# A change to a kernel

A Trainium2 kernel in raw Bass for eight cores. Each change is traced through the code before it is run; then its result is given, and at the end why.

## The inputs

From the reference program:

~~~python
D_MODEL = 1024
BATCH = 1
SEQ = 512
DEPTH = 1
CHUNK = 64
Q_BLOCK = 128
HEAD_DIM = 64
N_HEADS_FOX = D_MODEL // (2 * HEAD_DIM)
N_HEADS_DIFF = D_MODEL // (2 * HEAD_DIM)
FOX_WIDTH = N_HEADS_FOX * HEAD_DIM
DIFF_WIDTH = N_HEADS_DIFF * HEAD_DIM
MIX_WIDTH = FOX_WIDTH + DIFF_WIDTH
DIFF_HALF = HEAD_DIM // 2
IN_PROJ_WIDTH = 3 * FOX_WIDTH + N_HEADS_FOX + 3 * DIFF_WIDTH
REL_BUCKETS = 32
REL_MAX_DIST = 128
PLE_DIM = 256
PEER_HEADS = 8
PEER_N_KEYS = 128
PEER_N_EXPERTS = PEER_N_KEYS * PEER_N_KEYS
PEER_KEY_DIM = 256
PEER_TOPK = 16
PEER_TOKEN_BLOCK = 128
EPS = 1e-6
NEG_INF = -1e30
kernel_name = "fox_diffattn_peer_hybrid_layer"
_drawn_inputs = setup_inputs
def setup_inputs(seed: int = 0) -> dict:
    key = jax.random.key(seed)
    ks = jax.random.split(key, 32)
    nrm = lambda k, shape, scale: jax.random.normal(k, shape, jnp.float32) * scale
    gain = lambda k, shape: 1.0 + 0.1 * jax.random.normal(k, shape, jnp.float32)
    return {
        "x": nrm(ks[0], (BATCH, SEQ, D_MODEL), 1.0),
        "p": nrm(ks[1], (DEPTH, BATCH, SEQ, PLE_DIM), 1.0),
        "mix_norm": gain(ks[2], (DEPTH, D_MODEL)),
        "w_in": nrm(ks[3], (DEPTH, D_MODEL, IN_PROJ_WIDTH), D_MODEL ** -0.5),
        "b_f": 3.0 + 0.5 * jax.random.normal(ks[4], (DEPTH, N_HEADS_FOX), jnp.float32),
        "fox_q_gain": gain(ks[5], (DEPTH, HEAD_DIM)),
        "fox_k_gain": gain(ks[6], (DEPTH, HEAD_DIM)),
        "diff_q_gain": gain(ks[7], (DEPTH, DIFF_HALF)),
        "diff_k_gain": gain(ks[8], (DEPTH, DIFF_HALF)),
        "lambda_q1": nrm(ks[9], (DEPTH, DIFF_HALF), 0.1),
        "lambda_k1": nrm(ks[10], (DEPTH, DIFF_HALF), 0.1),
        "lambda_q2": nrm(ks[11], (DEPTH, DIFF_HALF), 0.1),
        "lambda_k2": nrm(ks[12], (DEPTH, DIFF_HALF), 0.1),
        "diff_sub_gain": gain(ks[13], (DEPTH, HEAD_DIM)),
        "rel_bias_table": nrm(ks[14], (REL_BUCKETS, N_HEADS_DIFF), 0.5),
        "w_out": nrm(ks[15], (DEPTH, MIX_WIDTH, D_MODEL), MIX_WIDTH ** -0.5),
        "peer_norm": gain(ks[16], (DEPTH, D_MODEL)),
        "peer_w_query": nrm(ks[17], (DEPTH, D_MODEL, PEER_HEADS * PEER_KEY_DIM), D_MODEL ** -0.5),
        "peer_sub_keys": nrm(ks[18], (DEPTH, PEER_HEADS, 2, PEER_N_KEYS, PEER_KEY_DIM // 2),
                             (PEER_KEY_DIM // 2) ** -0.5),
        "peer_expert_in": nrm(ks[19], (DEPTH, PEER_N_EXPERTS, D_MODEL), D_MODEL ** -0.5),
        "peer_expert_out": nrm(ks[20], (DEPTH, PEER_N_EXPERTS, D_MODEL), 0.5),
        "ple_norm": gain(ks[21], (DEPTH, D_MODEL)),
        "ple_w_gate": nrm(ks[22], (DEPTH, D_MODEL, D_MODEL), D_MODEL ** -0.5),
        "ple_w_proj": nrm(ks[23], (DEPTH, PLE_DIM, D_MODEL), PLE_DIM ** -0.5),
    }
def setup_inputs(seed=0):
    import zlib
    import numpy as np
    out = dict(_drawn_inputs(seed))
    spreads = {}
    factors = {'lambda_q2': 3.573, 'ple_norm': 3.442}
    for name, (base, spread) in spreads.items():
        noise = np.random.default_rng([zlib.crc32(name.encode()), seed]).standard_normal(out[name].shape)
        drawn = base * np.exp(spread * noise) if base else spread * noise
        out[name] = __import__('jax').numpy.asarray(drawn.astype(out[name].dtype))
    for name, factor in factors.items():
        out[name] = (out[name] * factor).astype(out[name].dtype)
    return out
~~~

## The kernel

This version passes the check below. Parts that the changes do not touch are left out, as marked.

~~~python
from contextlib import ExitStack
import numpy as np
import concourse.bass as bass
from concourse import mybir
ALU = mybir.AluOpType
ACT = mybir.ActivationFunctionType
AX_X = mybir.AxisListType.X
F32 = mybir.dt.float32
F32R = mybir.dt.float32r
U32 = mybir.dt.uint32
CORES = 8
P = 128
SEQ = 512
HALF_SEQ = SEQ // 2
D = 1024
OWN = SEQ // CORES
HALF_D = D // 2
GROUPS = 2
GROUP = OWN // GROUPS
QUARTERS = P // GROUP
QUARTER_D = D // QUARTERS
TILES = SEQ // P
OWN_TILE = TILES
CHUNKS = D // P
# ... lines 25 to 27 left out
PAIRS = HEADS // 2
FOURS = HEADS // QUARTERS
# ... lines 30 to 39 left out
STEPS = HEADS // 2
ROUNDS = HEADS // QUARTERS
# ... lines 42 to 49 stand in the diff
LAMBDA_INIT = 0.2
K_UNIT = TILES
VF_UNIT = TILES + 2 * PAIRS
UNITS = VF_UNIT + TILES
EARLY_UNITS = VF_UNIT + TILES // 2
BLOCKS = 16
K_BLOCK, VF_BLOCK = 4, 12
RAW_RING, SPLIT_RING = 3, 5
# ... lines 58 to 60 left out
GROUP_TILES = PAIRS + FOURS
S_TILES = GROUPS * GROUP_TILES
IDENT, MEAN64, SAME, IDENT2, IOTA = 0, 128, 256, 384, 448
CONST_COLS = 464
def slot(b):
    return (b - VF_BLOCK) % SPLIT_RING
def units_of_block(b):
    if b < K_BLOCK:
        return TILES - 1
    return K_UNIT + b - K_BLOCK if b < VF_BLOCK else UNITS - 1
def blocks_of_unit(u):
    if u < K_UNIT:
        return range(0, K_BLOCK)
    return [u] if u < VF_UNIT else range(VF_BLOCK, BLOCKS)
def layer(nc, x, x_tok, x_own, consts, mean_cols, own_masks, head_rows, cols, mix_row, peer_rows, lambdas, b_f,
          bucket_hot, rel_table, w_blocks, w_forget, w_q, w_out, w_query, sub_keys, experts, w_gate, w_proj, p_t, out,
          rel_rows):
    with ExitStack() as whole:
# ... lines 79 to 82 left out
        def sb(name, shape, dtype=F32):
            size = int(np.prod(shape[1:])) * 4
            t = nc.alloc_sbuf_tensor_at(name, shape, dtype, offset=at[0])
            at[0] += (size + 31) // 32 * 32
            assert at[0] <= nc.sbuf_usable_end, (name, at[0] - nc.sbuf_usable_end)
            return t
# ... lines 89 to 91 left out
            def sb(self, name, shape, dtype=F32):
                size = int(np.prod(shape[1:])) * 4
                t = nc.alloc_sbuf_tensor_at(name, shape, dtype, offset=self.at)
                self.at += (size + 31) // 32 * 32
                assert self.at <= self.end, (name, self.at - self.end)
                return t
        banks = whole.enter_context(nc.psum_tensor("banks", [P, 8, 512], F32))
# ... lines 99 to 163 left out
        k_sq = sb("k_sq", [P, SEQ])
        k_lo = nc.alloc_sbuf_tensor_at("k_lo", [P, SEQ], F32R, offset=work_at)
        k_hi = sb("k_hi", [P, SEQ], F32R)
# ... lines 167 to 195 left out
        spread = sb("spread", [P, 2, GROUP])
        n_sb = sb("n_sb", [P, QUARTER_D])
        n2T = sb("n2T", [P, GROUPS, 2, P])
        junk = sb("junk", [P, QUARTER_D])
        end = at[0]
        early = Region(att_at, k_end)
        x_sb = early.sb("x_sb", [P, TILES, D])
        early = Region(vf_at, p_at)
        tok = early.sb("tok", [P, TILES + 1, D])
        early = Region(p_at, p_end)
        x_mine = early.sb("x_mine", [P, D])
# ... lines 207 to 218 left out
        mix_gain = early.sb("mix_gain", [1, D])
# ... lines 220 to 227 left out
        late = Region(fifth_at, late_nT_at)
        w_query_of = [late.sb(f"w_query{k}", [P, CHUNKS, 2, 2 * KEY_DIM]) for k in range(2)]
        x_dup0 = late.sb("x_dup0", [P, D])
        late = Region(split_at, split_end)
        w_query_of += [late.sb(f"w_query{k}", [P, CHUNKS, 2, 2 * KEY_DIM]) for k in range(2, STEPS)]
        late = Region(late_nT_at, nT_end)
        first_ring = late.sb("first_ring", [P, FIRST_RING, 2 * D])
# ... lines 235 to 241 stand in the diff
        p_sbT = late.sb("p_sbT", [P, 2, OWN])
        x_dup1 = late.sb("x_dup1", [P, D])
        ple = late.sb("ple", [P, GROUPS, QUARTER_D])
        gate = late.sb("gate", [P, GROUPS, QUARTER_D])
        res = late.sb("res", [P, GROUPS, QUARTER_D])
# ... lines 247 to 269 left out
        k_squared, k_low, k_mean = sem("k_squared"), sem("k_low"), sem("k_mean")
# ... lines 271 to 284 left out
        gathered = [sem(f"gathered{k}") for k in range(RING)]
        last_out = sem("last_out")
        z_ready, act_ready, spread_ready, summed = (sem("z_ready"), sem("act_ready"), sem("spread_ready"),
                                                    sem("summed"))
# ... lines 289 to 291 left out
        F_BANK, Q_BANK, QT_BANK, GAIN_BANKS, REL_BANKS = 0, 1, 7, (6, 7), (2, 3)
# ... lines 293 to 301 stand in the diff
        TURNED_ORDER = (0, 2, 4, 6, 1, 3, 5, 7)
        PICKS_FROM = (0, 1, 8) + tuple(range(TOPK, PICKS, TOPK))
        SMALL_LOADS = 8
        def group_of(s):
            return s // GROUP_TILES
        def pair_of(s):
            return s % GROUP_TILES if s % GROUP_TILES < PAIRS else None
        def four_of(s):
            return s % GROUP_TILES - PAIRS
# ... lines 311 to 314 left out
        def turned_width(s):
            return P if pair_of(s) is None else OWN
        def o_cols(g, first, last):
            at_col = g * HALF_SEQ
            return slice(at_col + first * GROUP, at_col + last * GROUP)
        def w_part(lo, b):
            four, fifth = ((w_hi4, w_hi5), (w_lo4, w_lo5))[lo]
            return four[:, slot(b), :] if slot(b) < SPLIT_RING - 1 else fifth[:]
        def turned_tokens(i, q):
            return banks[:, i % 2 * 2 + q, :].rearrange("p (c t) -> p c t", t=P)
        def of_tile(part, i, q):
            return nT[:, i // 2, part, q * CHUNKS // 2:(q + 1) * CHUNKS // 2, i % 2 * P:(i % 2 + 1) * P]
        def in_halves(row):
            return row.rearrange("p (a n) -> p a n", a=2)
        def quarter(r):
# ... lines 330 to 337 stand in the diff
        with nc.Block("layer") as block:
            @block.sync
            def _(sp):
                def load_block(b):
                    if b >= RAW_RING:
                        sp.wait_ge(lo_made, b - RAW_RING + 1)
                    sp.dma_start(w_raw[:, b % RAW_RING, :], w_blocks[b]).then_inc(raw_in[b % RAW_RING], 16)
# ... lines 345 to 348 left out
                sp.dma_start(x_sb[:, 0, HALF_D:D], x[0:P, HALF_D:D]).then_inc(x_in[0], 16)
                sp.dma_start(con[:, IDENT:IDENT + P], consts[:, IDENT:IDENT + P]).then_inc(ident_in, 16)
                load_block(0)
                load_block(1)
                load_tokens(1)
                load_block(2)
                load_block(3)
# ... lines 356 to 369 left out
                load_block(K_BLOCK)
# ... lines 371 to 373 left out
                for b in range(K_BLOCK + 1, K_BLOCK + 3):
                    load_block(b)
# ... lines 376 to 379 left out
                for r in range(QUARTERS):
                    sp.dma_start(peer_row[quarter(r)], peer_rows[r].partition_broadcast(GROUP)).then_inc(late_in, 16)
                sp.dma_start(h[:].rearrange("p g n -> p (g n)"), x_own).then_inc(late_in, 16)
                sp.wait_ge(rel_moved, 16)
                sp.wait_ge(turned, 2 * TILES)
# ... lines 385 to 395 stand in the diff
                        sp.wait_ge(hot_ready, 2)
                        sp.dma_start(sk[:].rearrange("p k s c n -> p (k s c n)"), sub_keys).then_inc(sk_in, 16)
                sp.wait_ge(lo_made, BLOCKS)
# ... lines 399 to 406 left out
                sp.wait_ge(o_done, S_TILES)
# ... lines 408 to 410 left out
                for g in range(GROUPS):
                    sp.wait_ge(added, g + 1)
                    sp.dma_start(out[:, g * QUARTER_D:(g + 1) * QUARTER_D], res[:, g]).then_inc(stored, 16)
                sp.wait_ge(stored, 16 * GROUPS)
            @block.gpsimd
            def _(pool):
# ... lines 417 to 423 left out
                def low_part(b):
                    pool.wait_ge(hi_made, b + 1)
                    if b >= SPLIT_RING:
                        pool.wait_ge(proj_done, units_of_block(b - SPLIT_RING) + 1)
                    nc.gpsimd.tensor_tensor(w_part(1, b), w_raw[:, b % RAW_RING, :], w_part(0, b).bitcast(F32),
                                            ALU.subtract).then_inc(lo_made, 1)
# ... lines 430 to 434 left out
                nc.gpsimd.tensor_copy(mean_hi[:].rearrange("p m q -> p (m q)"), means).then_inc(hot_ready, 1)
# ... lines 436 to 449 stand in the diff
                            pool.wait_ge(mask_in, 32)
                        nc.gpsimd.tensor_tensor(rel_bias[:, pair], rel_bias[:, pair], d_mask[:],
                                                ALU.add).then_inc(bias_ready, 1)
                for j in range(PICKS):
                    if j in PICKS_FROM:
# ... lines 455 to 470 stand in the diff
                                                                                     axis=0)).then_inc(done, 16)
            @block.tensor
            def _(pe):
# ... lines 474 to 489 left out
                def wide_chunk(u, c):
# ... lines 491 to 506 left out
                    first, last = c == 0, c == CHUNKS - 1
# ... lines 508 to 551 left out
                def key_means(n):
                    pe.wait_ge(k_low, n + 1)
# ... lines 554 to 559 left out
                    nc.tensor.matmul(banks[:, MEAN_BANK, :], mean, k_lo[:], start=False, stop=True).then_inc(k_mean, 1)
                def tile_scores(s):
# ... lines 562 to 590 left out
                def turn_weights(s):
                    if s >= 2:
                        pe.wait_ge(pT_ready, s - 1)
                    pe.wait_ge(diag_ready, s + 1)
                    wide = turned_width(s)
                    for i in range(seen(s) // P):
                        weights_of = p_sb[:, s % P_RING, i * P:(i + 1) * P]
                        turned_to = banks[:, PT_BANKS[s % 2], i * wide:(i + 1) * wide]
                        if pair_of(s) is None:
                            t = nc.tensor.transpose(turned_to, weights_of, ident)
                        else:
                            t = nc.tensor.matmul(turned_to, weights_of, diag[:, s % 2, :], start=True, stop=True)
                    t.then_inc(pT_done, 1)
                def times_values(s):
# ... lines 605 to 647 left out
                def project_diff(g):
                    pe.wait_ge(wo_in, 16)
                    pe.wait_ge(sub_done, g + 1)
                    if g:
                        pe.wait_ge(s_max, S_TILES)
# ... lines 653 to 664 left out
                def turn_own(k):
                    if k == 1:
                        pe.wait_ge(pT_ready, S_TILES)
# ... lines 668 to 675 left out
                def query_step(k):
# ... lines 677 to 681 left out
                    else:
                        pe.wait_ge(s_max, GROUP_TILES)
# ... lines 684 to 710 left out
                def copy_tokens(g, half):
# ... lines 712 to 716 left out
                    for part in range(2):
                        r = 2 * half + part
                        if part:
                            pe.wait_ge(dup_ps, 2 * n + 1)
                        nc.tensor.matmul(banks[:, DUP_BANK, part * QUARTER_D:(part + 1) * QUARTER_D],
                                         con[quarter(r), SAME:SAME + P], n_sb[quarter(r), :], start=True,
# ... lines 723 to 726 left out
                for i, place in enumerate(((0, 3), (1, 2), (1, 5), (2, 5))):
                    after(*place, turn_tokens, i + 1)
# ... lines 729 to 732 left out
                for s in range(PAIRS):
                    after(K_UNIT + s + 2, 1, tile_scores, s)
                    after(K_UNIT + s + 2, 6, turn_weights, s)
                    after(K_UNIT + s + 3, 0, times_values, s)
                after(K_UNIT + PAIRS + 2, 5, sub_means, 0)
                for four in range(FOURS):
                    after(K_UNIT + PAIRS + 2 * four + 3, 1, tile_scores, PAIRS + four)
                    after(K_UNIT + PAIRS + 2 * four + 3, 6, turn_weights, PAIRS + four)
# ... lines 741 to 743 left out
                for u in range(EARLY_UNITS):
# ... lines 745 to 747 left out
                    for c in range(CHUNKS):
# ... lines 749 to 754 stand in the diff
                last_but_one, last = EARLY_UNITS, EARLY_UNITS + 1
                for s in range(PAIRS, GROUP_TILES):
                    times_values(s)
                more(last_but_one, range(0, 2))
# ... lines 759 to 786 stand in the diff
                own_mean(1)
                def embed(g):
                    pe.wait_ge(ple_in, 32)
                    pe.wait_ge(dup_out, 2 * GROUPS)
                    by_quarters(PLE_BANK, range(2), lambda c, r: w_p[:, c, columns(r)],
                                lambda c: p_sbT[:, c, g * GROUP:(g + 1) * GROUP], 0, 1, g * QUARTER_D).then_inc(ple_ps, 1)
                def gates(g, chunks):
                    pe.wait_ge(wg_in, 16)
                    pe.wait_ge(sc_out, STEPS)
                    for c in chunks:
                        pe.wait_ge(own_T, 2 * (GROUPS + g) + c % 2 + 1)
# ... lines 798 to 804 stand in the diff
                            query_step(k)
                        if j == at_pick + 1:
                            turn_query(k)
                        if j == at_pick + 2:
                            query_scores(k)
                    if j in COPY_AT:
                        copy_tokens(1, COPY_AT.index(j))
# ... lines 812 to 817 left out
                    if j in GATES_BEFORE:
                        at_chunk = 2 * (j - GATES_BEFORE[0])
                        t = gates(0, TURNED_ORDER[at_chunk:at_chunk + 2])
                        if j == GATES_BEFORE[-1]:
# ... lines 822 to 834 stand in the diff
                gates(1, TURNED_ORDER[2:]).then_inc(gate_ps, 1)
            @block.scalar
            def _(act):
                nc.scalar.preload_act_table_set("natural_log_exp_and_others")
                def high_part(b):
                    act.wait_ge(raw_in[b % RAW_RING], 16 * (b // RAW_RING) + 16)
                    if b >= SPLIT_RING:
                        act.wait_ge(proj_done, units_of_block(b - SPLIT_RING) + 1)
                    nc.scalar.copy(w_part(0, b), w_raw[:, b % RAW_RING, :]).then_inc(hi_made, 1)
                act.wait_ge(eps_ready, 1)
                def inverse_rms(i):
                    act.wait_ge(x_in[i], 16)
                    s = slice(0 if i else HALF_D, D)
# ... lines 848 to 852 left out
                    nc.scalar.activation(ln_ms[:, i:i + 1], ssq[:, i:i + 1], ACT.Ln, scale=1.0 / D,
# ... lines 854 to 866 left out
                high_part(0)
                half_high(0, 0)
                high_part(1)
                half_high(0, 1)
                inverse_rms(1)
                high_part(2)
                high_part(3)
# ... lines 874 to 879 left out
                high_part(K_BLOCK)
                act.wait_ge(small_in, 16 * SMALL_LOADS)
                act.wait_ge(filled, 1)
# ... lines 883 to 889 stand in the diff
                act.wait_ge(q_rt, 1)
# ... lines 891 to 897 left out
                def key_squares(n):
# ... lines 899 to 901 left out
                    for squares in (k_sq, k_hi):
                        nc.scalar.activation(squares[:], banks[:, PROJ_BANK + n % 2, :], ACT.Square).then_inc(k_squared, 1)
# ... lines 904 to 910 left out
                def weights(s):
                    act.wait_ge(s_shift, s + 1)
                    row = p_sb[:, s % P_RING, 0:seen(s)]
                    nc.scalar.activation(row, row, ACT.Exp, bias=shift[:, s:s + 1],
                                         accum_out=total[:, s:s + 1]).then_inc(p_ready, 1)
                o_flat = o_sq[:].rearrange("p n t -> p (n t)")
                def sub_squares(g):
                    act.wait_ge(o_done, g * GROUP_TILES + PAIRS)
# ... lines 919 to 927 left out
                    nc.scalar.activation(o_flat, o_flat, ACT.Exp, scale=-0.5).then_inc(sub_ri, 1)
# ... lines 929 to 936 stand in the diff
                        sub_squares(0)
                    if n == PAIRS + 2:
                        sub_inverse(0)
                        weights(PAIRS)
                    if n < 2 * PAIRS:
                        key_inverse(n)
                weights(PAIRS + 1)
# ... lines 944 to 947 left out
                def own_inverse(k):
                    act.wait_ge(m_ps, k + 1)
                    nc.scalar.activation(own_ln[:, k:k + 1], banks[:, MS_BANK, k:k + 1], ACT.Ln,
                                         scale=1.0 / D, bias=eps).then_inc(m_ln, 1)
# ... lines 952 to 974 left out
                def expert_softmax(k):
                    act.wait_ge(soft_in, k + 1)
                    nc.scalar.activation(g_exp[:, k, :], best[:, k % 2, :], ACT.Exp, bias=neg_best[:, k:k + 1],
                                         accum_out=g_sum[:, k:k + 1]).then_inc(soft_exp, 1)
                def activate(j):
                    act.wait_ge(z_ready, j + 1)
                    nc.scalar.activation(act_z[:, j:j + 1], z[:, j:j + 1], ACT.Gelu).then_inc(act_ready, 1)
                def tokens_out(g, half):
                    act.wait_ge(dup_ps, 4 * g + 2 * half + 2)
                    if g:
                        act.wait_ge(o_done, S_TILES)
# ... lines 986 to 988 left out
                def sigmoid(g):
                    act.wait_ge(gate_ps, g + 1)
                    nc.scalar.activation(gate[:, g], banks[:, GATE_BANKS[g], 0:QUARTER_D], ACT.Sigmoid,
# ... lines 992 to 995 left out
                query_turned_out(0)
# ... lines 997 to 1010 stand in the diff
                            query_out(k)
                        if j == at_pick + 1:
                            query_turned_out(k)
                        if j == at_pick + 2:
                            scores_out(k)
                    if j - 1 in COPY_AT:
                        tokens_out(1, COPY_AT.index(j - 1))
# ... lines 1018 to 1021 left out
                    if j == PICKS - 2:
# ... lines 1023 to 1030 stand in the diff
                nc.scalar.preload_act_table(ACT.Sigmoid)
                act.wait_ge(m_ri, GROUPS + 2)
# ... lines 1033 to 1035 left out
            def _(dve):
# ... lines 1037 to 1046 left out
                def half_low(i, q):
                    dve.wait_ge(n_hi, 2 * i + q + 1)
                    nc.vector.tensor_tensor(of_tile(1, i, q), turned_tokens(i, q), of_tile(0, i, q).bitcast(F32),
                                            ALU.subtract).then_inc(n_lo, 1)
# ... lines 1051 to 1057 left out
                def low_part(b):
                    dve.wait_ge(hi_made, b + 1)
                    nc.vector.tensor_tensor(w_part(1, b), w_raw[:, b % RAW_RING, :], w_part(0, b).bitcast(F32),
                                            ALU.subtract).then_inc(dve_lo_made, 1)
                dve.wait_ge(first_sq, 1)
                nc.vector.tensor_scalar(first_eps, first_ssq, 1.0 / D, EPS, ALU.mult, ALU.add).then_inc(first_mean, 1)
                norm_tokens(0)
                low_part(0)
                half_low(0, 0)
                low_part(1)
# ... lines 1068 to 1084 left out
                nc.vector.tensor_tensor(w_f_parts[:, :, LOW_AT:LOW_AT + HEADS], w_f[:],
                                        w_f_parts[:, :, 0:HEADS].bitcast(F32), ALU.subtract).then_inc(wf_lo, 1)
# ... lines 1087 to 1105 left out
                nc.vector.tensor_tensor(lam[:, 4:5], lam[:, 3:4], lam[:, 2:3], ALU.subtract).then_inc(lam_step, 1)
# ... lines 1107 to 1139 left out
                def forget_sums():
                    dve.wait_ge(f_step, 4)
                    dve.wait_ge(f_low, 2)
                    nc.vector.tensor_tensor(fz[:, 3, :], fz[:, 3, :], fz[:, 1, :], ALU.subtract).then_inc(f_low, 1)
# ... lines 1144 to 1147 left out
                def forget_rows():
# ... lines 1149 to 1152 left out
                    nc.vector.scalar_tensor_tensor(out=c_rows[LOW_AT:], in0=fz[:, 2, :], scalar=-1.0,
                                                   in1=c_rows[0:HEADS].bitcast(F32), op0=ALU.mult,
                                                   op1=ALU.subtract).then_inc(c_ready, 1)
# ... lines 1156 to 1172 left out
                def score_max(s):
                    pair, n_keys = pair_of(s), seen(s)
                    dve.wait_ge(s_done, s + 1)
                    if s >= P_RING:
                        dve.wait_ge(pT_done, s - P_RING + 1)
                    if pair is None:
                        dve.wait_ge(mask_in, 32)
                    elif s < PAIRS:
                        dve.wait_ge(bias_ready, PAIRS if s == P_RING - 1 else s + 1)
                    mask = f_mask[:, SEQ - n_keys:] if pair is None else rel_bias[:, pair, SEQ - n_keys:]
                    nc.vector.tensor_tensor_reduce(out=p_sb[:, s % P_RING, 0:n_keys],
                                                   in0=banks[:, s_bank(s), 0:n_keys], in1=mask,
                                                   scale=1.0, scalar=LOWEST, op0=ALU.add, op1=ALU.max,
                                                   accum_out=top[:, s:s + 1]).then_inc(s_max, 1)
                    dve.wait_ge(s_max, s + 1)
                    nc.vector.tensor_scalar(shift[:, s:s + 1], top[:, s:s + 1], -1.0, None,
                                            ALU.mult).then_inc(s_shift, 1)
                def weight_diag(s):
                    if s == 0:
                        dve.wait_ge(lam_step, 7)
                    dve.wait_ge(p_ready, s + 1)
                    nc.vector.reciprocal(inv[:, s:s + 1], total[:, s:s + 1]).then_inc(t_inv, 1)
                    dve.wait_ge(t_inv, s + 1)
                    if pair_of(s) is None:
                        row = p_sb[:, s % P_RING, 0:seen(s)]
                        nc.vector.tensor_scalar(row, row, inv[:, s:s + 1], None, ALU.mult).then_inc(diag_ready, 1)
                        return
                    if s >= 2:
                        dve.wait_ge(pT_done, s - 1)
                    nc.vector.tensor_scalar(diag[:, s % 2, :], ident2, inv[:, s:s + 1], sign, ALU.mult,
                                            ALU.mult).then_inc(diag_ready, 1)
                def weights_out(s):
                    dve.wait_ge(pT_done, s + 1)
                    if s >= 2:
                        dve.wait_ge(o_done, s - 1)
                    n = seen(s) // P * turned_width(s)
                    nc.vector.tensor_copy(pT[:, s % 2].rearrange("p i t -> p (i t)")[:, 0:n],
                                          banks[:, PT_BANKS[s % 2], 0:n]).then_inc(pT_ready, 1)
                def fox_out(g):
                    dve.wait_ge(o_done, (g + 1) * GROUP_TILES)
                    nc.vector.tensor_copy(oT[:, g, 0:PAIRS, :].rearrange("p n t -> p (n t)"),
                                          banks[:, O_BANK, o_cols(g, 0, PAIRS)]).then_inc(o_out, 1)
                def diff_out(g):
                    dve.wait_ge(sub_ri, g + 1)
                    dve.wait_ge(scaled, 3)
                    nc.vector.scalar_tensor_tensor(out=oT[:, g, PAIRS:, :].rearrange("p n t -> p (n t)"),
                                                   in0=banks[:, O_BANK, o_cols(g, PAIRS, 2 * PAIRS)],
                                                   scalar=col[:, SUB_G:SUB_G + 1],
                                                   in1=o_sq[:].rearrange("p n t -> p (n t)"), op0=ALU.mult,
                                                   op1=ALU.mult).then_inc(sub_done, 1)
                spread_queries()
                for n in range(2 * PAIRS):
# ... lines 1225 to 1228 left out
                    if n == PAIRS + 2:
                        diff_out(0)
# ... lines 1231 to 1237 left out
                    if s is not None:
                        weights_out(s)
                value_out(VF_UNIT)
                score_max(PAIRS + 1)
                weight_diag(PAIRS + 1)
                weights_out(PAIRS + 1)
# ... lines 1244 to 1250 left out
                def own_columns(k):
                    if k >= GROUPS:
                        dve.wait_ge(qy_ps, STEPS)
                    for j in range(2):
                        dve.wait_ge(own_turned, 2 * k + j + 1)
                        at_gain = OWN_G[k // GROUPS] + QUARTERS * j
                        nc.vector.tensor_tensor(
                            n2T[:, k % GROUPS, j].rearrange("p (r t) -> p r t", t=GROUP),
                            banks[:, TURN_BANKS[j], 0:P].rearrange("p (r t) -> p r t", t=GROUP),
                            col[:, at_gain:at_gain + QUARTERS].unsqueeze(2).to_broadcast([P, QUARTERS, GROUP]),
                            ALU.mult).then_inc(own_T, 1)
                def own_norm(g):
                    dve.wait_ge(m_ri, g + 1)
                    if g:
                        dve.wait_ge(dup_ps, 4)
                    nc.vector.scalar_tensor_tensor(out=n_sb[:], in0=h[:, g, :], scalar=own_rstd[:, g:g + 1],
                                                   in1=peer_row[:], op0=ALU.mult, op1=ALU.mult).then_inc(own_normed, 1)
                dve.wait_ge(late_in, 16 * (QUARTERS + 1))
# ... lines 1269 to 1275 stand in the diff
                        dve.wait_ge(top_step, steps[0])
# ... lines 1277 to 1279 left out
                    def each(op, after=(0, 0)):
                        done = []
                        for c in range(2):
# ... lines 1283 to 1285 left out
                            done.append(steps[0])
                        return done
                    def decode(first, last, side):
                        n = last - first
                        places, numbers = pos[:, first:last], pick[:, :, 0:n, 0:side]
# ... lines 1291 to 1305 left out
                        nc.vector.scalar_tensor_tensor(out=idx[:, k * TOPK + first:k * TOPK + last], in0=key[:, 0, 0:n],
                                                       scalar=float(KEYS), in1=key[:, 1, 0:n], op0=ALU.mult,
                                                       op1=ALU.add).then_inc(idx_ready, 1)
                        if k == STEPS - 1:
                            dve.wait_ge(idx_ready, STEPS + 2)
                            for part in range(2):
                                nc.vector.tensor_scalar(idx_parts[:, part:part + 1], idx[:, PICKS - 1:], 2, part,
# ... lines 1313 to 1326 left out
                    if k == 0:
# ... lines 1328 to 1334 left out
                        step(nc.vector.max(b[:, 0:8], cand2[:, 0:64]))
                        phase()
# ... lines 1337 to 1347 stand in the diff
                    if k:
# ... lines 1349 to 1357 left out
                    phase()
# ... lines 1359 to 1364 stand in the diff
                    nc.vector.reciprocal(g_inv[:, k:k + 1], g_sum[:, k:k + 1]).then_inc(g_step, 1)
                    dve.wait_ge(g_step, 2 * k + 1)
                    nc.vector.tensor_scalar(g_all[:, k * TOPK:(k + 1) * TOPK], g_exp[:, k, :], g_inv[:, k:k + 1], None,
                                            ALU.mult).then_inc(g_step, 1)
# ... lines 1369 to 1375 stand in the diff
                                                   accum_out=z[:, j:j + 1]).then_inc(z_ready, 1)
                def expert_spread(j):
                    dve.wait_ge(act_ready, j + 1)
                    dve.wait_ge(g_step, 2 * (j // TOPK) + 2)
                    if j >= 2:
# ... lines 1381 to 1398 stand in the diff
                own_columns(1)
                own_norm(1)
                def embedded(g):
                    dve.wait_ge(gated, g + 1)
                    dve.wait_ge(ple_out, 1)
# ... lines 1404 to 1419 stand in the diff
                        lift(GROUPS, Y_BANKS[0])
                    if since == TURN_GROUP:
                        own_columns(GROUPS)
                expert_spread(PICKS - 1)
                dve.wait_ge(summed, PICKS)
                lift(GROUPS + 1, Y_BANKS[1])
# ... lines 1426 to 1448 left out
        np.broadcast_to(np.arange(TOPK), (P, TOPK))], axis=1).astype(np.float32)
# ... lines 1450 to 1524 left out
~~~

## The check

Each version is built for the chip and then run in the instruction-level simulator with its race detector on. The run must end, and the outputs must be finite and agree with the reference within bounds. A version can fail by a data race, a semaphore race, a deadlock, NaN or inf, wrong values, a read of memory that it has not written, or a refusal by the build. The simulator fills memory that was never written with NaN and refuses most reads of bytes that still belong to an earlier tile.

## Change 1, to the kernel above

~~~diff
--- before.py
+++ after.py
@@ -42,8 +42,10 @@
 EARLY_GATES = 5
 PICKS = STEPS * TOPK
 GROUP_PICKS = PICKS // GROUPS
-RING = 6
-FIRST_RING = 2
+FIRST_RING, LATE_RING = 2, 4
+RING = FIRST_RING + LATE_RING
+FIRST_TWICE = 2 * FIRST_RING
+AHEAD_PICKS = FIRST_RING
 EPS = 1e-6
 NEG = -1e30
 LOWEST = -3.0e38
@@ -235,7 +237,7 @@
         late = Region(wide_at, wide_end)
         w_o = late.sb("w_o", [P, CHUNKS, D])
         late = Region(wide_at, wide_end)
-        late_ring = late.sb("late_ring", [P, RING - FIRST_RING, 2 * D])
+        late_ring = late.sb("late_ring", [P, LATE_RING, 2 * D])
         late = Region(att_at, att_end)
         w_g = late.sb("w_g", [P, CHUNKS, D])
         w_p = late.sb("w_p", [P, 2, D])
@@ -293,9 +295,11 @@
         SUB_BANKS, OUT_BANKS, MS_BANK, TURN_BANKS = (1, 6), (6, 0), 7, (2, 3)
         DUP_BANK, QY_BANK, QYT_BANK, SC_BANK = 6, 1, 6, 0
         Y_BANKS, GATE_BANKS, PLE_BANK = (5, 4), (0, 1), 6
-        QUERY_AT = {1: 3, 2: 6, 3: 10}
-        CHOOSE_AT = {7: 1, 16: 2, 24: 3}
-        COPY_AT = (14, 18)
+        QUERY_AT = {1: 4, 2: 10, 3: 14}
+        CHOOSE_FROM = {1: 7, 2: 14, 3: 20}
+        CHOOSE_PARTS = 4
+        SOFT_AT = {CHOOSE_FROM[k] + CHOOSE_PARTS - 1: k for k in CHOOSE_FROM}
+        COPY_AT = (22, 24)
         LIFT_GROUP, TURN_GROUP, MEAN_GROUP = 2, 3, 4
         EMBED_BEFORE = (PICKS - 7, PICKS - 6)
         GATES_BEFORE = range(PICKS - 5, PICKS - 1)
@@ -330,8 +334,15 @@
             return slice(r * GROUP, (r + 1) * GROUP)
         def columns(r):
             return slice(r * QUARTER_D, (r + 1) * QUARTER_D)
+        def place_of(j):
+            return j % FIRST_RING if j < FIRST_TWICE else (j - FIRST_RING) % RING
+        def uses_before(j):
+            return sum(place_of(i) == place_of(j) for i in range(j))
+        def pick_before(j):
+            earlier = [i for i in range(j) if place_of(i) == place_of(j)]
+            return earlier[-1] if earlier else None
         def gathered_rows(j, first, last):
-            place = j % RING
+            place = place_of(j)
             if place < FIRST_RING:
                 return first_ring[:, place, first:last]
             return late_ring[:, place - FIRST_RING, first:last]
@@ -385,11 +396,11 @@
                 for r in range(QUARTERS):
                     rows = bass.AP(rel_rows.tensor, r // 2 * REL_COLS, [[1, GROUP], [2 * REL_COLS, PAIRS], [1, SEQ]])
                     sp.dma_start(rel_bias[quarter(r)], rows).then_inc(rel_moved, 16)
-                load_block(K_BLOCK + 3)
+                for b in range(K_BLOCK + 3, K_BLOCK + SPLIT_RING):
+                    load_block(b)
                 sp.wait_ge(q_ps, 1)
-                load_block(K_BLOCK + 4)
                 sp.dma_start(w_o[:], w_out.rearrange("(c p) n -> p c n", p=P)).then_inc(wo_in, 16)
-                for b in range(K_BLOCK + 5, BLOCKS):
+                for b in range(K_BLOCK + SPLIT_RING, BLOCKS):
                     load_block(b)
                     if b == K_BLOCK + 6:
                         sp.wait_ge(f_done, 1)
@@ -436,14 +447,13 @@
                 low_part(K_BLOCK)
                 pool.wait_ge(small_in, 16 * SMALL_LOADS)
                 nc.gpsimd.tensor_copy(head_hot[:].rearrange("g n p -> g (n p)"), hot_raw[:]).then_inc(hot_ready, 1)
-                low_part(K_BLOCK + 1)
-                low_part(K_BLOCK + 2)
-                for n in range(2 * PAIRS + 1):
-                    if n < 2 * PAIRS:
-                        pool.wait_ge(k_squared, 2 * n + 2)
-                        nc.gpsimd.tensor_tensor(k_lo[:], k_sq[:], k_hi[:].bitcast(F32), ALU.subtract).then_inc(k_low, 1)
-                    if K_BLOCK + 3 + n < BLOCKS:
-                        low_part(K_BLOCK + 3 + n)
+                for b in range(K_BLOCK + 1, K_BLOCK + SPLIT_RING):
+                    low_part(b)
+                for n in range(2 * PAIRS):
+                    pool.wait_ge(k_squared, 2 * n + 2)
+                    nc.gpsimd.tensor_tensor(k_lo[:], k_sq[:], k_hi[:].bitcast(F32), ALU.subtract).then_inc(k_low, 1)
+                    if K_BLOCK + SPLIT_RING + n < BLOCKS:
+                        low_part(K_BLOCK + SPLIT_RING + n)
                     for pair in range(2 * n, 2 * n + 2) if n < 2 else ():
                         if pair == 0:
                             pool.wait_ge(rel_moved, 16 * (1 + QUARTERS))
@@ -455,16 +465,16 @@
                         pool.wait_ge(idx_ready, PICKS_FROM.index(j) + 1)
                     if j == 0:
                         pool.wait_ge(proj_done, UNITS)
-                    if j == FIRST_RING:
+                    if j == FIRST_TWICE:
                         pool.wait_ge(h_ps, GROUPS)
-                    if j >= RING:
-                        pool.wait_ge(summed, j - RING + 1)
+                    if pick_before(j) is not None:
+                        pool.wait_ge(summed, pick_before(j) + 1)
                     if j < PICKS - 1:
                         nc.gpsimd.indirect_dma_start(out=gathered_rows(j, 0, 2 * D), out_offset=None, in_=experts,
                                                      in_offset=bass.IndirectOffsetOnAxis(ap=idx[:, j:j + 1], axis=0)
-                                                     ).then_inc(gathered[j % RING], 16)
+                                                     ).then_inc(gathered[place_of(j)], 16)
                 pool.wait_ge(idx_ready, STEPS + 4)
-                for part, done in enumerate((gathered[(PICKS - 1) % RING], last_out)):
+                for part, done in enumerate((gathered[place_of(PICKS - 1)], last_out)):
                     nc.gpsimd.indirect_dma_start(out=gathered_rows(PICKS - 1, part * D, (part + 1) * D),
                                                  out_offset=None, in_=experts.rearrange("e (a d) -> (e a) d", a=2),
                                                  in_offset=bass.IndirectOffsetOnAxis(ap=idx_parts[:, part:part + 1],
@@ -749,6 +759,14 @@
                         wide_chunk(u, c)
                         for step, args in between.get((u, c), ()):
                             step(*args)
+                def sum_pick(j):
+                    pe.wait_ge(spread_ready, j + 1)
+                    for r in range(QUARTERS):
+                        t = nc.tensor.matmul(banks[quarter(r), Y_BANKS[j // GROUP_PICKS], 0:QUARTER_D],
+                                             spread[:, j % 2, :],
+                                             gathered_rows(j, D + r * QUARTER_D, D + (r + 1) * QUARTER_D),
+                                             start=(j % GROUP_PICKS == 0), stop=((j + 1) % GROUP_PICKS == 0))
+                    t.then_inc(summed, 1)
                 def more(u, chunks):
                     for c in chunks:
                         wide_chunk(u, c)
@@ -759,28 +777,31 @@
                 project_fox(0)
                 more(last_but_one, range(2, 5))
                 turn_own(0)
-                more(last_but_one, range(5, 6))
+                more(last_but_one, range(5, 8))
+                more(last, range(0, 2))
                 own_mean(0)
                 query_step(0)
-                more(last_but_one, range(6, 8))
+                more(last, range(2, 4))
                 turn_query(0)
-                more(last, range(0, 1))
+                more(last, range(4, 5))
                 query_scores(0)
+                more(last, range(5, 8))
+                tile_scores(GROUP_TILES)
                 copy_tokens(0, 0)
-                tile_scores(GROUP_TILES)
-                more(last, range(1, 3))
+                tile_scores(GROUP_TILES + 1)
                 copy_tokens(0, 1)
-                more(last, range(3, 8))
-                for s in range(GROUP_TILES, S_TILES + 2):
-                    if GROUP_TILES < s + 1 < S_TILES:
-                        tile_scores(s + 1)
-                    if s - 2 >= GROUP_TILES and pair_of(s - 2) is not None:
-                        times_values(s - 2)
-                    if s < S_TILES:
-                        turn_weights(s)
+                for s in range(GROUP_TILES, GROUP_TILES + PAIRS + 1):
+                    turn_weights(s)
+                    if s > GROUP_TILES:
+                        times_values(s - 1)
+                    if s + 2 < S_TILES:
+                        tile_scores(s + 2)
                 sub_means(1)
+                turn_weights(S_TILES - 1)
                 for s in range(GROUP_TILES + PAIRS, S_TILES):
                     times_values(s)
+                for j in range(AHEAD_PICKS):
+                    sum_pick(j)
                 project_diff(1)
                 project_fox(1)
                 turn_own(1)
@@ -798,7 +819,7 @@
                         t = by_quarters(GATE_BANKS[g], [c], lambda c, r: w_g[:, c, columns(r)],
                                         lambda c: own_chunk(g, c), 0, CHUNKS - 1)
                     return t
-                for j in range(PICKS):
+                for j in range(AHEAD_PICKS, PICKS):
                     since = j - GROUP_PICKS
                     for k, at_pick in QUERY_AT.items():
                         if j == at_pick:
@@ -822,13 +843,7 @@
                             t.then_inc(gate_ps, 1)
                     if j == PICKS - 1:
                         pe.wait_ge(last_out, 16)
-                    pe.wait_ge(spread_ready, j + 1)
-                    for r in range(QUARTERS):
-                        t = nc.tensor.matmul(banks[quarter(r), Y_BANKS[j // GROUP_PICKS], 0:QUARTER_D],
-                                             spread[:, j % 2, :],
-                                             gathered_rows(j, D + r * QUARTER_D, D + (r + 1) * QUARTER_D),
-                                             start=(j % GROUP_PICKS == 0), stop=((j + 1) % GROUP_PICKS == 0))
-                    t.then_inc(summed, 1)
+                    sum_pick(j)
                 turn_own(GROUPS + 1)
                 gates(1, TURNED_ORDER[:2])
                 own_mean(GROUPS + 1)
@@ -883,7 +898,7 @@
                 nc.scalar.copy(w_f_parts[:, :, 0:HEADS], w_f[:]).then_inc(wf_hi, 1)
                 act.wait_ge(lam_step, 4)
                 nc.scalar.activation(lam[:, 2:4], lam[:, 0:2], ACT.Exp).then_inc(lam_exp, 1)
-                for b in range(K_BLOCK + 1, K_BLOCK + 3):
+                for b in range(K_BLOCK + 1, K_BLOCK + SPLIT_RING):
                     high_part(b)
                 act.wait_ge(q_step, 3)
                 nc.scalar.activation(q_ms[:, 2, :], q_ms[:, 1, :], ACT.Ln, bias=eps).then_inc(q_rt, 1)
@@ -929,8 +944,8 @@
                 for n in range(2 * PAIRS + 1):
                     if n < 2 * PAIRS:
                         key_squares(n)
-                    if K_BLOCK + 3 + n < BLOCKS:
-                        high_part(K_BLOCK + 3 + n)
+                    if K_BLOCK + SPLIT_RING + n < BLOCKS:
+                        high_part(K_BLOCK + SPLIT_RING + n)
                     if 1 <= n <= PAIRS:
                         weights(n - 1)
                     if n == PAIRS + 1:
@@ -997,14 +1012,17 @@
                 scores_out(0)
                 tokens_out(0, 0)
                 tokens_out(0, 1)
-                expert_softmax(0)
-                for s in range(GROUP_TILES, S_TILES):
+                for s in range(GROUP_TILES, S_TILES - 1):
                     weights(s)
                 sub_squares(1)
                 sub_inverse(1)
+                weights(S_TILES - 1)
+                expert_softmax(0)
+                for j in range(AHEAD_PICKS):
+                    activate(j)
                 own_squares(1)
                 own_inverse(1)
-                for j in range(PICKS):
+                for j in range(AHEAD_PICKS, PICKS):
                     since = j - GROUP_PICKS
                     for k, at_pick in QUERY_AT.items():
                         if j == at_pick:
@@ -1023,8 +1041,8 @@
                         act.wait_ge(ple_ps, GROUPS)
                         nc.scalar.copy(ple[:].rearrange("p g n -> p (g n)"), banks[:, PLE_BANK, :]).then_inc(ple_out, 1)
                     activate(j)
-                    if j in CHOOSE_AT:
-                        expert_softmax(CHOOSE_AT[j])
+                    if j in SOFT_AT:
+                        expert_softmax(SOFT_AT[j])
                 nc.scalar.preload_act_table_set("natural_log_exp_and_others")
                 own_squares(GROUPS + 1)
                 own_inverse(GROUPS + 1)
@@ -1269,7 +1287,6 @@
                 dve.wait_ge(h_ps, 1)
                 lift(0, OUT_BANKS[0])
                 own_columns(0)
-                own_norm(0)
                 steps = [0]
                 def choose(k):
                     def phase():
@@ -1337,11 +1354,16 @@
                         step(nc.vector.max_index(pos[:, 0:8], b[:, 0:8], cand2[:, 0:64]))
                         phase()
                         decode(1, 8, 8)
+                        yield
                         dve.wait_ge(sc_out, 1)
+                    if k:
+                        yield
                     others = each(lambda c: nc.vector.match_replace(work[:, c, :], v16[:, c, 0:8], scores[:, k % 2, c, :],
                                                                     LOWEST), best8)
                     next8 = each(lambda c: nc.vector.max(v16[:, c, 8:16], work[:, c, :]), others)
                     each(lambda c: nc.vector.max_index(i16[:, c, 8:16], v16[:, c, 8:16], work[:, c, :]), next8)
+                    if k:
+                        yield
                     step(sums(TOPK, cand[:]))
                     phase()
                     flat = cand[:].rearrange("p a b -> p (a b)")
@@ -1359,6 +1381,8 @@
                     step(nc.vector.max_index(pos[:, 8:16], b[:, 8:16], cand2[:]))
                     phase()
                     dve.sem_inc(soft_in, 1)
+                    if k:
+                        yield
                     decode(0 if k else 8, TOPK, TOPK)
                 def expert_weights(k):
                     dve.wait_ge(soft_exp, k + 1)
@@ -1369,7 +1393,7 @@
                 def expert_dot(j):
                     if j % GROUP_PICKS == 0:
                         dve.wait_ge(dup_out, 2 * (j // GROUP_PICKS) + 2)
-                    dve.wait_ge(gathered[j % RING], 16 * (j // RING) + 16)
+                    dve.wait_ge(gathered[place_of(j)], 16 * uses_before(j) + 16)
                     rows_in = gathered_rows(j, 0, D)
                     nc.vector.tensor_tensor_reduce(out=rows_in, in0=x_dup[j // GROUP_PICKS][:], in1=rows_in, scale=1.0,
                                                    scalar=0.0, op0=ALU.mult, op1=ALU.add,
@@ -1381,18 +1405,30 @@
                         dve.wait_ge(summed, j - 1)
                     nc.vector.tensor_scalar(spread[:, j % 2, :], ident4, act_z[:, j:j + 1], g_all[:, j:j + 1], ALU.mult,
                                             ALU.mult).then_inc(spread_ready, 1)
-                choose(0)
-                expert_weights(0)
+                first_choice = choose(0)
+                next(first_choice)
+                own_norm(0)
                 value_out(VF_UNIT + 2)
                 value_out(VF_UNIT + 3)
-                for s in range(GROUP_TILES, S_TILES + 2):
-                    if s < S_TILES:
-                        score_max(s)
-                    if GROUP_TILES <= s - 1 < S_TILES:
-                        weight_diag(s - 1)
-                    if GROUP_TILES <= s - 2:
-                        weights_out(s - 2)
-                diff_out(1)
+                score_max(GROUP_TILES)
+                score_max(GROUP_TILES + 1)
+                for s in range(GROUP_TILES, S_TILES):
+                    weight_diag(s)
+                    if s > GROUP_TILES:
+                        weights_out(s - 1)
+                    if s + 2 < S_TILES:
+                        score_max(s + 2)
+                    if s == GROUP_TILES + 1:
+                        for _ in first_choice:
+                            pass
+                    if s == GROUP_TILES + PAIRS:
+                        diff_out(1)
+                        expert_weights(0)
+                        for j in range(AHEAD_PICKS):
+                            expert_dot(j)
+                weights_out(S_TILES - 1)
+                for j in range(AHEAD_PICKS):
+                    expert_spread(j)
                 fox_out(1)
                 dve.wait_ge(h_ps, 2)
                 lift(1, OUT_BANKS[1])
@@ -1404,16 +1440,20 @@
                     nc.vector.tensor_tensor(gate[:, g], gate[:, g], ple[:, g], ALU.mult).then_inc(lifted, 1)
                     dve.wait_ge(lifted, g + 1)
                     nc.vector.tensor_tensor(res[:, g], gate[:, g], h[:, g], ALU.add).then_inc(added, 1)
-                for j in range(PICKS):
+                choices = {}
+                for j in range(AHEAD_PICKS, PICKS):
                     if j == PICKS - 1:
                         expert_spread(j - 1)
                     expert_dot(j)
-                    if 0 < j < PICKS - 1:
+                    if AHEAD_PICKS < j < PICKS - 1:
                         expert_spread(j - 1)
-                    if j in CHOOSE_AT:
-                        choose(CHOOSE_AT[j])
-                    if j - 2 in CHOOSE_AT:
-                        expert_weights(CHOOSE_AT[j - 2])
+                    for k, at_pick in CHOOSE_FROM.items():
+                        if j == at_pick:
+                            choices[k] = choose(k)
+                        if at_pick <= j < at_pick + CHOOSE_PARTS:
+                            next(choices[k], None)
+                        if j == at_pick + CHOOSE_PARTS + 1:
+                            expert_weights(k)
                     since = j - GROUP_PICKS
                     if since == LIFT_GROUP:
                         dve.wait_ge(summed, GROUP_PICKS)
~~~

### Trace

**Step 1, the hunks.**
- Constants: `RING` is still 2 + 4 = 6. `FIRST_TWICE` = 4, `AHEAD_PICKS` = 2. `late_ring` keeps 4 places, so no bytes grow.
- `QUERY_AT`, `CHOOSE_FROM`, `SOFT_AT`, `COPY_AT`: new pick positions.
- `place_of`, `uses_before`, `pick_before`: ring mapping, `gathered` thresholds, `summed` waits.
- SP, ACT and Pool: block 8 is loaded and split before the key loop, and blocks 9..15 move one trip earlier.
- Pool gathers: the `h_ps` wait moves to pick 4.
- PE: `sum_pick` is factored out. Unit 15 finishes earlier, group 1's tile loop is redone, and picks 0 and 1 are summed before `project_diff(1)` (bank 5, `spread`, `first_ring`).
- ACT: `weights(11)`, `expert_softmax(0)` and two `activate` calls are reordered.
- DVE: `choose` is a generator, the tile loop is redone, and two dots and spreads run ahead.

**Step 2, ring places.** Picks 0..9 get places 0,1,0,1,2,3,4,5,0,1. Pick 2 waits `summed` 1, pick 3 waits 2, and picks 4..7 have no predecessor. Pick 8 follows pick 2, so it waits 3. Pick 63 takes 61 % 6 = 1, and its predecessor is 57. The thresholds for place 0 are 16 (pick 0), 32 (pick 2) and 48 (pick 8). Each gather is issued only after the previous use was summed, so two in-flight DMAs never fill one count. Does a gather overwrite a row still being dotted? `sum_pick` waits `spread_ready`, which follows `activate` and so the dot. Closed.

**Step 3, memory under the rings.** `first_ring` lies over nT, and pick 0 waits `proj_done, UNITS`. `late_ring` shares `wide_at` with `w_o`. It is first used at pick 4, behind `pool.wait_ge(h_ps, GROUPS)`. Would picks 2 and 3 need `h_ps`? Their places are 0 and 1 in `first_ring`, so no.

**Step 4, blocks.** `load_block(8)` waits `lo_made` 6, which is the Pool's `low_part(5)`. `high_part(8)` waits `raw_in[2]` 48 and `proj_done` 4, and `high_part(5)` waits that same 4. Pool reaches `low_part(5)` without needing block 8. In the key loop, n=0 takes block 9 and waits `proj_done` 5, the unit that `key_squares(0)` reads. n=3 takes block 12 (8), and n=6 takes 15 (11). Pool's loop covers 9..15 too, and dropping n=8 loses nothing.

**Step 5, could SP hold ACT?** `high_part(7)` now precedes ACT's `q_step` wait, and `load_block(7)` follows SP's `rel_moved, 16` and `turned, 8`. The engine that copies the relative table out, and when, is left out. If ACT did so after `q_rt`, this would be a cycle. The printed lines do not show that. Likewise `load_block(11)` stands after `f_done`, and ACT now asks for it at n=2. The matmul that raises `f_done` is left out. F_BANK is 0, a low bank needed early, but that is no proof.

**Step 6, group 1 tiles.** PAIRS is 4, FOURS 2, GROUP_TILES 6 and S_TILES 12. DVE first does `score_max(6)` and `score_max(7)`, matching PE's two early `tile_scores`.
- s=6: DVE diag(6), max(8). PE turn(6), scores(8).
- s=7: DVE diag(7), out(6), max(9), rest of choose(0). PE turn(7), values(6), scores(9).
- s=9: diag(9), out(8), max(11). PE turn(9), values(8), scores(11).
- s=10: diag(10), out(9). PE turn(10), values(9).

`turn_weights(s)` needs `pT_ready` s-1, already given by out(s-2). `weights_out(s-1)` needs `pT_done` s and `o_done` s-2, both earlier. `score_max(s+2)` needs `pT_done` s+3-P_RING. Even for a ring of two that is s+1, which PE gives without a new DVE action. No cycle.

**Step 7, the end of group 1.** ACT does weights(6..10), then `sub_squares(1)` at `o_done` 10 = values(9). PE then runs `sub_means(1)`, which frees ACT's inverse. DVE's `diff_out(1)` waits `sub_ri` 2. ACT goes on to weights(11), whose shift was made at s=9, and to softmax(0), whose `soft_in` came at s=7. So `expert_weights(0)` proceeds. DVE then does dot(0), dot(1), diag(11), out(10), out(11), spread(0), spread(1). PE does turn(11), values(10), values(11), sum(0), sum(1). ACT activates between. All resolve.

Can `times_values(10)` write the output bank while `diff_out(1)` reads it? It needs `pT_ready` 11 from out(10), which is after `diff_out(1)` in DVE's queue and behind its completed dots. Ordered.

**Step 8, bank 5.** `sum_pick(0)` now starts before `fox_out(1)` reads O_BANK, whose number is left out. If it were 5, PE writes would meet a VectorE read, which the Trainium skill's PSUM page calls a collision. The pairs `PT`/`TURN` (2,3), scores in the low banks, 6 for `SUB_BANKS[1]` while outputs are held, and `PROJ_BANK + n % 2` needing two adjacent banks point to 4,5 for projections and 7 for outputs. Bank 5's old reader is then a value unit, copied out by DVE before its spread. This is the riskiest new access, and it closes by inference only.

**Step 9, bank 6 and bank 0.** `sub_means(1)` writes 6, which `tokens_out(0, 1)` read. ACT did that before weights(6), and PE has since waited on `diag_ready` 7. `tile_scores(7)` may reuse the score bank after `query_scores(0)`. `copy_tokens(0, 0)` stands between in both versions; in the old code its norm came before `choose(0)`, so there it did not protect that bank. The tile's own waits are left out. `tile_scores(7)` now precedes `copy_tokens(0, 1)`. Bank 1, likely that of `tile_scores(6)`, was read by `query_out`, ahead of `turn_query`.

**Step 10, own_norm moved.** `copy_tokens(0, 0)` needs it. DVE reaches it after the first part of choose(0), which needs only the query scores PE has already issued. No cycle.

**Step 11, choose parts.** For k=1, picks 7..10 run four `next` calls. The fourth decodes and ends, with default None. `soft_in` rises at pick 9, softmax runs after `activate(10)`, and weights at 12. Spread(16) needs `g_step` 4, available. Gather 16 waits `idx_ready` 4, made at pick 10, and DVE never needs row 16 before then. k=2 runs 14..17 with weights at 19. k=3 runs 20..23 with weights at 25. Scores for k come at picks 6, 12 and 16, before 7, 14 and 20. `scores[:, 1]` is rewritten at 16, after choose(1)'s reads. For k=0 only one yield fires, and the `for` drains the rest.

**Step 12, copies and trips.** `QYT_BANK` 6 is last used at pick 15. `DUP_BANK` 6 is used at 22 and 24, read at 23 and 25, and pick 32 needs `dup_out` 4. PE at 24 has passed sum(23), whose activation follows the first read. DVE: j=2 dots only, j=3 spreads 2, j=62 spreads 61, j=63 spreads 62 then dots. Each spread happens once.

**Step 13, weighing.** Ring counts, queue cycles and generator positions agree. What remains is unseen: O_BANK against bank 5, closed for `PROJ`'s part by the `value_out` calls before `expert_spread`, and the relative-table order in step 5. The forecast is a pass, with a deadlock or a bank race as the residual risks.

Verdict before the run: it passes the check (chance of passing: 77 in 100).

### Result

The version passed the check. It also gave the right result on a Trainium2 chip.

## Why change 1 passed

A near version deadlocked:

~~~text
DeadlockException: Deadlock detected!
simulate(): machine quiescent with 46 timeline(s) still parked — deadlock:
  core 0 I-1559: parked on SemWait { wait: SyncWait { sync_type: semaphore, id: 219, ant_name: Some("spread_ready"), wait_mode: sem_ge_imm, wait_value: Some(1), wait_reg: None }, receive_overhead_ns: 29 }
  core 0 I-227: parked on SemWait { wait: SyncWait { sync_type: semaphore, id: 181, ant_name: Some("o_done"), wait_mode: sem_ge_imm, wait_value: Some(12), wait_reg: None }, receive_overhead_ns: 0 }
[cut]
~~~

From that version to this one:

~~~diff
--- before.py
+++ after.py
@@ -798,9 +798,9 @@
                         tile_scores(s + 2)
                 sub_means(1)
-                for j in range(AHEAD_PICKS):
-                    sum_pick(j)
                 turn_weights(S_TILES - 1)
                 for s in range(GROUP_TILES + PAIRS, S_TILES):
                     times_values(s)
+                for j in range(AHEAD_PICKS):
+                    sum_pick(j)
                 project_diff(1)
                 project_fox(1)
~~~

The code decides this: each engine takes its queue in order, so a wait holds back everything written behind it.

The fragile place is the tail of group 1. `sum_pick(0)` waits for `spread_ready` 1. VectorE raises it in `expert_spread(0)`, which stands behind `weights_out(S_TILES - 1)`. That call waits for `pT_done` 12, and only TensorE's `turn_weights(S_TILES - 1)` gives the twelfth count.

In this version `turn_weights(S_TILES - 1)` and both `times_values` calls stand before the `for j in range(AHEAD_PICKS): sum_pick(j)` loop. The turn needs only `diag_ready` 12 and `pT_ready` 10. VectorE gives both before it waits for `pT_done` 12, so the chain ends.

The near version put the loop before the turn. TensorE then parked on `spread_ready` 1, the printed wait of I-1559. VectorE's wait for `pT_done` 12 would be the other half of the cycle; that line is cut, so this half is likely. With `times_values(10)` and `times_values(11)` stuck behind the loop, `o_done` stays at 10. I-227's wait for 12 is a consequence, likely SyncE's `sp.wait_ge(o_done, S_TILES)`.

Data dependencies are the same in both versions; only the place in TensorE's queue differs.

The trace in hindsight. The forecast was right. Step 7 decided it: "PE does turn(11), values(10), values(11), sum(0), sum(1)", set against VectorE's out(11) before spread(0), is the order that keeps the queues free of a cycle. It did not say that the reverse order would hang. On recount, one statement is false. Step 1 says that blocks 9..15 move one trip earlier, but they move two: block 9 was taken at n=2 (`K_BLOCK + 3 + n`) and is now taken at n=0 (`K_BLOCK + SPLIT_RING + n`), since blocks 7 and 8 both leave the key loop. Step 4 used the right trips, so the forecast did not depend on it.

Steps 5, 8 and 9 rested on left-out lines: who moves the relative table, which unit raises `f_done`, the number of `O_BANK`, and the waits in `tile_scores`. The bank layout in step 8 was a guess. The pass settles that neither doubt of step 5 is a deadlock and that the detector saw no race on bank 5, 6 or 0. It does not show the bank numbers. The right result on the chip is one separate observation.

To carry over. When work from a later phase is moved into an engine's in-order queue, take its wait back through the producing engine's queue, and check that every count needed there comes from instructions placed before the moved work.
